# A change to a kernel

A Trainium2 kernel in raw Bass. Each change is traced through the code before it is run; then its result is given, and at the end why.

## The inputs

From the reference program:

~~~python
D_MODEL = 1024
BATCH = 1
SEQ = 256
DEPTH = 1
BRANCH_W = D_MODEL // 2
POOL_WINDOWS = (2, 4, 8, 16)
N_POOL_GROUPS = len(POOL_WINDOWS)
POOL_GROUP_W = BRANCH_W // N_POOL_GROUPS
DILATED_GROUPS = ((128, 1), (512, 4), (2048, 16))
N_ATT_GROUPS = len(DILATED_GROUPS)
HEAD_DIM = 64
HEADS_PER_GROUP = BRANCH_W // HEAD_DIM
N_ATT_HEADS = N_ATT_GROUPS * HEADS_PER_GROUP
QKV_W = N_ATT_HEADS * HEAD_DIM
Q_BLOCK = 128
NUM_BUCKETS = 32
MAX_DISTANCE = 1024
IN_W = 2 * BRANCH_W + 3 * QKV_W + BRANCH_W + 2 * D_MODEL
RMS_EPS = 1e-6
NEG_INF = -1e30
DEPTH_2 = 2
N_MIXERS = 2
N_CONV_LAYERS = (DEPTH_2 + N_MIXERS - 1) // N_MIXERS
N_ATTN_LAYERS = DEPTH_2 // N_MIXERS
CONV_WIDTH = 3
N_HEADS = 16
N_KV_HEADS = 4
HEAD_DIM_2 = D_MODEL // N_HEADS
GROUP = N_HEADS // N_KV_HEADS
WINDOW = 128
BLOCK = 128
NEG_INF_2 = -1e30
N_BUCKETS = 32
MAX_DISTANCE_2 = 128
PEER_HEADS = 8
N_KEYS = 128
N_EXPERTS = N_KEYS * N_KEYS
PEER_TOPK = 16
QUERY_DIM = 256
SUB_DIM = QUERY_DIM // 2
def setup_inputs(seed=0):
    out = dict(first_inputs(seed))
    for name, value in second_inputs(seed + 1).items():
        if name != "x":
            out[name + "_2"] = value
    return out
def setup_inputs(seed=0):
    import zlib
    import numpy as np
    out = dict(_drawn_inputs(seed))
    spreads = {}
    factors = {'b_gate': 8.0,
     'attn_norm_g_2': 8.0,
     'attn_sink_2': 8.0,
     'rel_bias_2': 8.0,
     'ffn_norm_g_2': 8.0,
     'peer_w_q_2': 3.716,
     'peer_subkeys_2': 3.732,
     'peer_u_2': 4.127,
     'peer_v_2': 3.7,
     'final_norm_g_2': 2.873}
    for name, (base, spread) in spreads.items():
        noise = np.random.default_rng([zlib.crc32(name.encode()), seed]).standard_normal(out[name].shape)
        drawn = base * np.exp(spread * noise) if base else spread * noise
        out[name] = __import__('jax').numpy.asarray(drawn.astype(out[name].dtype))
    for name, factor in factors.items():
        out[name] = (out[name] * factor).astype(out[name].dtype)
    return out
~~~

## The kernel

This version passes the check below. Parts that the changes do not touch are left out, as marked.

~~~python
from contextlib import ExitStack
import numpy as np
import concourse.bass as bass
from concourse import mybir
F32 = mybir.dt.float32
U32 = mybir.dt.uint32
ALU = mybir.AluOpType
ACT = mybir.ActivationFunctionType
AX_X = mybir.AxisListType.X
P = 128
SEQ = 256
D = 1024
TILES = SEQ // P
# ... lines 14 to 20 left out
NEWTON = (3.0, 12.0, 768.0)
BRANCH = 512
A_IN, A_GATE, Q1, K1, V1, B_GATE, G_LOG = 0, 512, 1024, 2560, 4096, 5632, 6144
GROUPS = ((128, 1), (512, 4), (2048, 16))
NG = len(GROUPS)
# ... lines 26 to 52 left out
C_ID, C_INV, C_IOTA = 0, 128, 1152
C_ALL = 1168
FILLS = ([0] + [1] * 12, [1] * 13, [1] * 12)
HEAD_W = NG * P
# ... lines 57 to 87 left out
    earlier = (UNITS * TOPK - turn + RING - 1) // RING if unit >= UNITS else 0
# ... lines 89 to 111 left out
def constants():
    c = np.zeros((P, C_ALL), np.float32)
    c[:, C_ID:C_ID + P] = np.eye(P)
    pos = np.arange(SEQ)
    for g in range(POOL_GROUPS):
        half = 1 << g
        count = np.minimum(pos + half - 1, SEQ - 1) - np.maximum(pos - half, 0) + 1
        c[:, C_INV + g * SEQ:C_INV + (g + 1) * SEQ] = np.float32(1) / count.astype(np.float32)
    c[:, C_IOTA:C_IOTA + TOPK] = np.arange(TOPK)
    return c
def build(nc, A, out):
    with ExitStack() as ctx:
        def sb(name, shape, dt=F32):
            return ctx.enter_context(nc.sbuf_tensor(name, shape, dt))
        def sem(name):
            return ctx.enter_context(nc.semaphore(name))
        ps = [ctx.enter_context(nc.psum_tensor(f"ps{i}", [P, 1024], F32)) for i in range(4)]
        psA, psB, psC, psD = ps
        wbuf = sb("wbuf", [P, 3, KC, 512])
        x = sb("x", [P, TILES, D])
        xn = sb("xn", [P, TILES, D])
        hT = sb("hT", [P, KC, SEQ])
        gain_row = sb("gain_row", [P, D])
        pf = sb("pf", [P, PF_ALL])
        const = sb("const", [P, C_ALL])
        sinks = sb("sinks", [P, HEADS2])
        sumsq = sb("sumsq", [P, TILES])
        meansq = sb("meansq", [P, TILES])
# ... lines 140 to 145 stand in the diff
        inv_count = const[:, C_INV:C_INV + 4 * SEQ].rearrange("p (g t) -> p g t", g=4)
        iota16 = const[:, C_IOTA:C_IOTA + TOPK]
        def at(first, *shape):
            n = int(np.prod(shape))
            v = arena[:, first:first + n]
            if len(shape) == 2:
                v = v.rearrange("p (a b) -> p a b", a=shape[0])
            elif len(shape) == 3:
                v = v.rearrange("p (a b c) -> p a b c", a=shape[0], b=shape[1])
            return v
        bias1 = at(0, TILES, HEADS1, ATT1)
        hT4 = at(6144, KC, TILES, 3 * CLASS)
        q1 = at(9216, NG, SEQ)
        k1 = at(9984, NG, SEQ)
        v1 = at(10752, TILES, NG * P)
        prob1 = at(11520, 4, ATT1)
        probT1 = at(13056, 4, 3, P)
        att1 = at(15360, TILES, BRANCH)
        hank0 = at(20480, HEADS1, REACH)
        hank4 = at(22544, HEADS1, 2, CLASS)
        raw = at(23568, KC, SEQ)
        row_diag = at(25616, TILES, P)
        ones = at(25872, P)
        root_row = at(26000, SEQ)
        row_diag2 = at(27392, P)
        ones2 = at(27520, P)
# ... lines 172 to 189 left out
        spare = const[:, C_INV:C_INV + 1024].rearrange("p (k c) -> p k c", k=2)
# ... lines 191 to 230 left out
        x_loaded = [sem(f"x_loaded{t}") for t in range(TILES)]
        const_loaded = sem("const_loaded")
        ident_loaded = sem("ident_loaded")
# ... lines 234 to 238 left out
        hank4_loaded = sem("hank4_loaded")
        hT4_done = sem("hT4_done")
        ones_ready = sem("ones_ready")
        roots_spread = sem("roots_spread")
        raw_act = sem("raw_act")
        raw_dve = sem("raw_dve")
        hT_scaled = sem("hT_scaled")
        first_landed = [sem(f"first_landed{g}") for g in range(NG)]
        bias2_loaded = [sem(f"bias2_loaded{t}") for t in range(TILES)]
        w4_landed = sem("w4_landed")
        wo2_landed = sem("wo2_landed")
        gain_loaded = sem("gain_loaded")
        subk_loaded = sem("subk_loaded")
        wpool_loaded = sem("wpool_loaded")
        w_landed = [sem(f"w_landed{b}") for b in range(3)]
        chunk_done = [sem(f"chunk_done{b}") for b in range(3)]
        sumsq_done = sem("sumsq_done")
        x_half = sem("x_half")
        sumsq_half = sem("sumsq_half")
        xn_half = sem("xn_half")
        out_half = sem("out_half")
        xn_done = sem("xn_done")
        half_turned = sem("half_turned")
        tile_turned = sem("tile_turned")
        tile_turned_act = sem("tile_turned_act")
        tile_turned_dve = sem("tile_turned_dve")
        dve_step = sem("dve_step")
# ... lines 266 to 271 stand in the diff
        exp1_done = sem("exp1_done")
        probT1_done = sem("probT1_done")
        probT1_copied = sem("probT1_copied")
        av1_done = sem("av1_done")
        att1_done = sem("att1_done")
        sig_done = sem("sig_done")
        gates_done = sem("gates_done")
        pooled_done = sem("pooled_done")
        mixed_done = sem("mixed_done")
        att1_turned = sem("att1_turned")
        ya_done = sem("ya_done")
        yb_done = sem("yb_done")
        merge_sig = sem("merge_sig")
        merged_done = sem("merged_done")
        x_added = sem("x_added")
        gc_copied = sem("gc_copied")
        conv_done = sem("conv_done")
        late_landed = [sem(f"late_landed{i}") for i in range(3)]
        near_done = sem("near_done")
        late_done = sem("late_done")
        edges_zero = sem("edges_zero")
        kv2_done = sem("kv2_done")
        k2_copied = sem("k2_copied")
        v2_copied = sem("v2_copied")
        q2_done = sem("q2_done")
        q2_copied = sem("q2_copied")
# ... lines 298 to 335 left out
        def cols(name, first):
            return A["blocks"][BLOCK_NAMES.index((name, first))].rearrange("p (k c) -> p k c", k=KC)
        def flat(b):
            return wbuf[:, b].rearrange("p k c -> p (k c)")
        def by_group(b):
            return flat(b)[:, 0:KC * HEAD_W].rearrange("p (g k c) -> p g k c", g=NG, k=KC)
        def by_chunk(b):
            return flat(b)[:, 0:KC * HEAD_W].rearrange("p (k c) -> p k c", k=KC)
        TURNED_TO = ((psA, psB), (psC, psD), (psD, psB), (psC, psD), (psA, psB))
        def bank1(u):
            return ps[2 + u // 2][:, (u % 2) * 512:(u % 2 + 1) * 512]
        def bank2(n, a):
            return (psB, psC)[n % 2][:, a * 512:(a + 1) * 512]
        def part_views(layer, part):
            h, t = part % PEER_HEADS, part // PEER_HEADS
            buf = (part - 1) % 2
            if part == 1 and layer:
                products, keyed = psA[:, 256:512], psA[:, 768:1024]
# ... lines 354 to 357 left out
        def first_views(layer):
            held, first = ((psD, 0), (psB, 384))[layer]
            return ([psA[:, m * 512:m * 512 + P] for m in range(2)], pqT[:, 1],
                    held[:].rearrange("p (a c) -> p a c", a=2)[:, :, first:first + P])
        def late_row(i, k):
            if i < 2 or k < 4:
                return late_w[i][:, k]
            return spare[:, k - 4] if k < 6 else spare2[:, k - 6]
        def near_columns(src, n):
            return src[:].rearrange("p (m t) -> p m t", m=4)[:, :, 0:n]
        def late_columns(i):
            return (psB[:, 0:512], psC[:, 512:1024], psB[:, 512:1024])[i].rearrange("p (m t) -> p m t", m=4)
        def tile_columns(n, t):
            return TURNED_TO[n][t][:].rearrange("p (c t) -> p c t", c=KC)
        block = ctx.enter_context(nc.Block())
        @block.sync
        def _(sp):
            def load_heads(i, b):
                sp.wait_ge(chunk_done[b], ONE + i)
                sp.dma_start(flat(b)[:, 0:KC * HEAD_W], A["heads"][i, b]).then_inc(w_landed[b], 16)
            def load_columns(h):
                half = slice(h * KC // 2, (h + 1) * KC // 2)
                sp.dma_start(hT[:, half], A["xT"][:, half]).then_inc(xT_loaded[h], 16)
            def load_first(g):
                sp.dma_start(flat(0)[:, g * KC * P:(g + 1) * KC * P], A["heads"][0, 0, :, g * KC * P:(g + 1) * KC * P])\
                    .then_inc(first_landed[g], 16)
            sp.dma_start(pf[:], A["pf"]).then_inc(param_loaded, 16)
            load_columns(0)
# ... lines 386 to 395 stand in the diff
            sp.dma_start(gain_row[:], A["final_gain"].partition_broadcast(P)).then_inc(gain_loaded, 16)
            for i in range(1, PAIRS1):
                for b in range(3):
                    load_heads(i, b)
            def load(b, use, src):
                if (b, use - 1) in FREED_BY:
                    reader, count = FREED_BY[b, use - 1]
                    sp.wait_ge({"queries": queries_done, "q2": q2_done, "kv2": kv2_done}[reader], count)
                else:
                    sp.wait_ge(chunk_done[b], ONE + done_value(b, use - 1))
                sp.dma_start(wbuf[:, b], src).then_inc(w_landed[b], 16)
            load(0, 4, cols("w_in", A_IN))
            load(1, 4, cols("w_in", A_GATE))
            load(2, 4, cols("w_in", B_GATE))
            for j in range(2):
                load(0, 5 + j, cols("w_in", G_LOG + j * 512))
                load(1, 5 + j, cols("w_in", G_LOG + D + j * 512))
                load(2, 5 + j, cols("w_proj", j * 512))
            load(0, 7, cols("w_out", 0))
            load(1, 7, cols("w_out", 512))
            load(2, 7, cols("conv_w_in", 2 * D))
            sp.wait_ge(mixed_done, 1)
            for i, first in enumerate((D, 2 * D)):
                sp.dma_start(late_w[i], cols("conv_w_in", first + 512)).then_inc(late_landed[i], 16)
            last_late = cols("conv_w_in", 512)
            sp.dma_start(late_w[2], last_late[:, 0:4]).then_inc(late_landed[2], 16)
# ... lines 422 to 425 left out
            sp.dma_start(subk, A["subk"][0].rearrange("p (c n) -> p c n", c=16)).then_inc(subk_loaded, 16)
            sp.dma_start(gain_row[:], A["ffn_norm_g_2"][0].partition_broadcast(P)).then_inc(gain_loaded, 16)
# ... lines 428 to 440 left out
            for c in range(2):
                sp.wait_ge(ring_free, RING + UNITS * TOPK - (2, 0)[c])
                sp.dma_start(wo2[c], cols("attn_w_o", c * 512)).then_inc(wo2_landed, 16)
            sp.dma_start(bias2[1][:, :, 0:SEQ], bass.AP(A["bias_rows2"].tensor, 0, [[1, P], [REL, HEADS2], [1, SEQ]])).then_inc(bias2_loaded[1], 16)
            sp.wait_ge(xn_done, step(3, 1))
            sp.dma_start(gain_row[:], A["ffn_norm_g_2"][1].partition_broadcast(P)).then_inc(gain_loaded, 16)
            sp.dma_start(last_gain, A["final_norm_g_2"].partition_broadcast(P)).then_inc(last_gain_loaded, 16)
            sp.wait_ge(keys_done, NPARTS)
            sp.dma_start(subk, A["subk"][1].rearrange("p (c n) -> p c n", c=16)).then_inc(subk_loaded, 16)
            load(*QUERY_FILLS[1][0], cols("peer_w_q1", 0))
            load(*OUT_FILL, cols("attn_w_o", 0))
            load(*QUERY_FILLS[1][1], cols("peer_w_q1", 512))
            sp.wait_ge(av2_done, 16)
            sp.dma_start(w4, cols("attn_w_o", 512)).then_inc(w4_landed, 16)
            load(*QUERY_FILLS[1][2], cols("peer_w_q1", 2 * 512))
            sp.wait_ge(out2_done, 1)
            sp.dma_start(w4, cols("peer_w_q1", 3 * 512)).then_inc(w4_landed, 16)
            sp.wait_ge(xn_done, step(6, 0))
            sp.dma_start(out[0:P], xn[:, 0]).then_inc(out_stored, 16)
            sp.wait_ge(xn_half, 1)
            sp.dma_start(out[P:2 * P, 0:512], xn[:, 1, 0:512]).then_inc(out_stored, 16)
            sp.wait_ge(xn_done, step(6, 1))
            sp.dma_start(out[P:2 * P, 512:D], xn[:, 1, 512:D]).then_inc(out_stored, 16)
            sp.wait_ge(out_stored, 48)
        @block.gpsimd
        def _(pool):
# ... lines 467 to 473 stand in the diff
                pool.dma_start(hank0[half], bass.AP(A["bias_rows1"].tensor, r, [[CLASSES, CLASS], [ROWS1, HEADS1], [1, REACH]]))\
                    .then_inc(hank0_loaded, 16)
            for r in range(2):
                half = slice(r * CLASS, (r + 1) * CLASS)
                for j in range(2):
                    pool.dma_start(hank4[half, :, j], bass.AP(A["bias_rows1"].tensor, REL + 2 * CLASS * (j ^ r),
                                                              [[1, CLASS], [ROWS1, HEADS1], [1, CLASS]])).then_inc(hank4_loaded, 16)
            nc.gpsimd.memset(uT[:], 0.0).then_inc(pads_zero, 1)
            pool.wait_ge(att1_done, 16)
            pool.dma_start(wpool, A["w_pool"][0].rearrange("g c d -> c g d")).then_inc(wpool_loaded, 16)
            pool.wait_ge(pooled_done, 1)
            nc.gpsimd.memset(cu[:], 0.0).then_inc(pads_zero, 1)
            def gathers(layer):
                if layer:
                    pool.wait_ge(x_added, 7)
                for unit in range(UNITS * layer, UNITS * (layer + 1)):
                    pool.wait_ge(expert_ready, unit + layer + (1 if unit == UNITS * layer else 2))
                    for g in range(UNIT_GROUPS):
                        if unit == UNITS * layer and g == UNIT_GROUPS // 2:
                            pool.wait_ge(expert_ready, unit + layer + 2)
                        for e in range(g * GROUP, (g + 1) * GROUP):
                            if unit == 0 and e in (3, 5, 7):
                                pool.wait_ge(late_done, e // 2)
                            if unit == 0 and e == 8:
                                pool.wait_ge(conv_done, 3)
                            if unit == UNITS and e == RING - 2:
# ... lines 500 to 502 left out
                            to, i = ring[:, place(unit, e)], apart_at(unit, e)
                            if i is None:
                                pool.indirect_dma_start(to, None, A[f"peer_uv{layer}"],
# ... lines 506 to 510 left out
                            halves = A[f"peer_uv{layer}"].rearrange("r (h d) -> (r h) d", h=2)
                            pool.indirect_dma_start(to[:, 0:D], None, halves, bass.IndirectOffsetOnAxis(ap=half_row[:, 0, i:i + 1], axis=0))\
                                .then_inc(half_landed[i], 16)
                            pool.indirect_dma_start(to[:, D:2 * D], None, halves, bass.IndirectOffsetOnAxis(ap=half_row[:, 1, i:i + 1], axis=0))\
                                .then_inc(landed[place(unit, e)], 16)
            gathers(0)
            pool.wait_ge(ring_free, RING + UNITS * TOPK - 5)
            pool.wait_ge(landed[place(UNITS - 1, TOPK - 2)], arrival(UNITS - 1, TOPK - 2))
            pool.dma_start(bias2[0][:, :, 0:SEQ], bass.AP(A["bias_rows2"].tensor, P, [[1, P], [REL, HEADS2], [1, SEQ]])).then_inc(bias2_loaded[0], 16)
            gathers(1)
        @block.scalar
        def _(act):
            def norm(k, t):
                nc.scalar.activation(xn[:, t], x[:, t], ACT.Square, accum_out=sumsq[:, t:t + 1]).then_inc(sumsq_done, 1)
            def norm_in_halves(layer):
                act.wait_ge(x_half, layer + 1)
                nc.scalar.activation(xn[:, 1, 0:512], x[:, 1, 0:512], ACT.Square, accum_out=small[:, 56:57]).then_inc(sumsq_half, 1)
                if layer == 0:
                    act.wait_ge(half_turned, 1)
                    for c in range(4):
                        last = nc.scalar.activation(hT[:, c, P:SEQ], tile_columns(3, 1)[:, c], ACT.Copy,
                                                    scale=pf[:, PF_ATT + c:PF_ATT + c + 1])
                    last.then_inc(tile_turned_act, 1)
                act.wait_ge(x_added, (6, 10)[layer])
                nc.scalar.activation(xn[:, 1, 512:D], x[:, 1, 512:D], ACT.Square, accum_out=sumsq[:, 1:2]).then_inc(sumsq_done, 1)
            def turned_out(n, t, gain):
                act.wait_ge(tile_turned, 2 * n + t - 1)
                src, to = tile_columns(n, t), slice(t * P, (t + 1) * P)
                if gain is None:
                    last = nc.scalar.activation(hT[:, 0:4, to], src[:, 0:4], ACT.Copy)
                else:
# ... lines 542 to 547 stand in the diff
                nc.scalar.activation(raw[:, c], hT[:, c], ACT.Copy, scale=pf[:, PF_NORM + c:PF_NORM + c + 1]).then_inc(raw_act, 1)
            act.wait_ge(xT_loaded[1], 16)
            for c in range(KC // 2, KC, 2):
                nc.scalar.activation(raw[:, c], hT[:, c], ACT.Copy, scale=pf[:, PF_NORM + c:PF_NORM + c + 1]).then_inc(raw_act, 1)
            for t in range(TILES):
                act.wait_ge(x_loaded[t], 16)
                norm(0, t)
            for i in range(PAIRS1):
                if i:
                    act.wait_ge(chunk_done[0], ONE + i + 1)
                    act.wait_ge(sc1_done, 4 * i)
                    nc.scalar.activation(q1.rearrange("p g (r a) -> p g r a", r=CLASSES),
                                         by_class(psA[:, 0:NG * SEQ].rearrange("p (g t) -> p g t", g=NG)), ACT.Copy,
                                         scale=HD ** -0.5).then_inc(q1_copied, 1)
                    act.wait_ge(chunk_done[1], ONE + i + 1)
                    nc.scalar.activation(k1.rearrange("p g (r a) -> p g r a", r=CLASSES),
                                         by_class(psB[:, 0:NG * SEQ].rearrange("p (g t) -> p g t", g=NG)), ACT.Copy)\
                        .then_inc(k1_copied, 1)
                for u in range(4):
                    act.wait_ge(max1_done, 4 * i + u + 1)
                    if i:
                        act.wait_ge(probT1_done, 4 * (i - 1) + u + 1)
                    nc.scalar.activation(prob1[:, u], bank1(u)[:, 0:ATT1], ACT.Exp, bias=small[:, u:u + 1], scale=-1.0,
                                         accum_out=small[:, 4 + u:5 + u]).then_inc(exp1_done, 1)
                act.wait_ge(chunk_done[2], ONE + i + 1)
                if i:
                    act.wait_ge(av1_done, 4 * i)
                lower, upper = slice(0, CLASS), slice(CLASS, P)
                halves = psB[:].rearrange("p (t c) -> p t c", t=TILES)
                nc.scalar.activation(v1[lower], halves[lower, :, 0:NG * P], ACT.Copy)
# ... lines 578 to 580 left out
            for n, (b, src, dst) in enumerate(((1, psB, sig_a), (2, psC, sig_b))):
                act.wait_ge(chunk_done[b], ONE + 5)
                nc.scalar.activation(dst, src[:], ACT.Sigmoid).then_inc(sig_done, 1)
            for j in range(2):
                act.wait_ge(merged_done, j) if j else act.wait_ge(gates_done, 2)
                for n, (b, src, dst) in ((1, (1, psB, sig_b)), (0, (0, psA, sig_a))):
# ... lines 587 to 599 left out
            nc.scalar.activation(gate_c, psB[:].rearrange("p (m t) -> p m t", m=4), ACT.Copy).then_inc(gc_copied, 1)
# ... lines 601 to 603 left out
            def softmax_exp(unit):
                act.wait_ge(topk_done, unit + (ONE + 1))
                scale = 1.0 if unit % UNITS else rinv[:, 0:1]
                nc.scalar.activation(gate_e, sel_v, ACT.Exp, bias=small[:, 8:9], scale=scale,
                                     accum_out=small[:, 9:10]).then_inc(gate_exp, 1)
            def first_queries_out(layer):
                q = NPARTS * layer
                products, turned, _ = first_views(layer)
# ... lines 612 to 617 left out
            def first_scores_out(layer):
                _, _, keyed = first_views(layer)
                act.wait_ge(first_lists_read, layer + 1)
                nc.scalar.activation(scores[:, 0, 0:2], keyed, ACT.Copy).then_inc(scores_ready, 1)
            def queries_out(layer, part):
                q = NPARTS * layer + part
                products, turned, _, _ = part_views(layer, part)
# ... lines 625 to 628 left out
            def scores_out(layer, part):
                q = NPARTS * layer + part
                _, _, keyed, kept = part_views(layer, part)
# ... lines 632 to 637 left out
            def keys_out(t):
                to = slice(t * P, (t + 1) * P)
                act.wait_ge(kv2_done, 2 * t + 1)
                nc.scalar.activation(kT2[:, :, to], psA[:, 0:2 * P].rearrange("p (c t) -> p c t", c=2), ACT.Copy).then_inc(k2_copied, 1)
            def values_out(t):
                act.wait_ge(kv2_done, 2 * t + 2)
                if t == 0:
                    nc.scalar.activation(v2[:, t], psA[:, 512:768], ACT.Copy).then_inc(v2_copied, 1)
                else:
                    act.wait_ge(xn_done, step(4, 1))
                    nc.scalar.activation(v2[:, t], psA[:, 512:768], ACT.Copy, scale=rinv[:, 1:2]).then_inc(v2_copied, 1)
            def peer(layer):
# ... lines 650 to 709 left out
                if layer == 0:
                    nc.scalar.activation(small[:, 60:61], ident[:, 0:1], ACT.Exp)
# ... lines 712 to 720 left out
            def attend(t):
# ... lines 722 to 726 left out
                def exp(n, a):
                    at_col = 2 * (n % 4) + a
                    act.wait_ge(max2_done, 2 * n + a + 1)
                    nc.scalar.activation(prob2[:, n % 3, a], prob2[:, n % 3, a], ACT.Exp, scale=-1.0,
                                         bias=small[:, 16 + at_col:17 + at_col],
                                         accum_out=small[:, 24 + at_col:25 + at_col]).then_inc(exp2_done, 1)
                for p in range(8 + 2):
                    if p >= 2:
                        copy_probs(8 * t + p - 2)
                    if t == 1 and p == 8:
                        nc.scalar.activation(small[:, 61:62], ident[:, 0:1], ACT.Gelu)
# ... lines 738 to 759 left out
        def _(pe):
# ... lines 761 to 771 left out
                pe.wait_ge(tile_turned_dve, 2 * n + t - 1)
            def tile_product(dst, b, m, t):
                for k in range(KC):
                    last = mm(dst[:, m * SEQ + t * P:m * SEQ + (t + 1) * P], wbuf[:, b, k, m * P:(m + 1) * P],
                              hT[:, k, t * P:(t + 1) * P], start=(k == 0), stop=(k == KC - 1))
                return last
            def mixer(n, t, j, src, halves=None, first=0, count=KC):
                b, use = MIXER_FILLS[n][j]
                pe.wait_ge(w_landed[b], landed_value(b, use))
                for k in range(first, first + count):
                    if halves is not None and k in (0, KC // 2):
                        pe.wait_ge(halves, 1 if k == 0 else 2)
                    last = mm(ps[t][:, j * 512:(j + 1) * 512], src[:, k, t * P:(t + 1) * P], wbuf[:, b, k],
                              start=(k == 0), stop=(k == KC - 1), skip_group_check=count < KC)
                if first + count < KC:
                    return
                if t == 1:
                    last.then_inc(chunk_done[b], 1)
                elif j == 1:
                    last.then_inc(mixer_out, 1)
            def columns(dst, b, use, src=hT, k0=0, k1=KC, count=True):
                pe.wait_ge(w_landed[b], landed_value(b, use))
                for m in range(4):
                    for k in range(k0, k1):
                        last = mm(dst[:, m * SEQ:(m + 1) * SEQ], wbuf[:, b, k, m * P:(m + 1) * P], src[:, k - k0],
                                  start=(k == k0), stop=(k == k1 - 1))
# ... lines 798 to 804 stand in the diff
                for g in range(NG):
# ... lines 806 to 811 stand in the diff
                    pe.wait_ge(first_landed[g], 16)
                    for k in range(KC):
                        if g == 0:
                            pe.wait_ge(raw_dve if k % 2 else raw_act, k // 2 + 1)
                        last = mm(psA[:, g * SEQ:(g + 1) * SEQ], by_group(0)[:, g, k], raw[:, k],
                                  start=(k == 0), stop=(k == KC - 1))
                last.then_inc(chunk_done[0], 1)
                pe.wait_ge(xn_done, step(0, 1))
                for t in range(TILES):
                    spread = mm(psD[:, 512 + t * P:512 + (t + 1) * P], ones, row_diag[:, t], start=True, stop=True)
                spread.then_inc(roots_spread, 1)
            def project_values(i):
                pe.wait_ge(w_landed[2], landed_value(2, i))
                pe.wait_ge(k1_copied, i + 1)
                pe.wait_ge(hT4_done, 1)
                for t in range(TILES):
                    for first, cols_of in ((0, slice(0, 2 * P)), (CLASS, slice(2 * P, 3 * P))):
                        for k in range(KC):
                            last = mm(psB[:, t * 512 + cols_of.start:t * 512 + cols_of.stop], hT4[:, k, t, first:first + P],
                                      by_chunk(2)[:, k, cols_of], start=(k == 0), stop=(k == KC - 1))
                last.then_inc(chunk_done[2], 1)
            def scores_of(i, t):
                for a in range(2):
                    if i:
                        pe.wait_ge(att1_done, 4 * (i - 1) + 2 * t + a + 1)
                for a in range(2):
                    rows = slice(HD * a, HD * a + HD)
                    mm(bank1(2 * t + a)[:, 0:SEQ], q1[rows, 0, t * P:(t + 1) * P], k1[rows, 0], start=True, stop=True)
                for r in range(2):
                    for j in range(2):
                        g, own = 1 + (j ^ r), slice((2 * t + r) * CLASS, (2 * t + r + 1) * CLASS)
                        for a in range(2):
                            rows = slice(HD * a, HD * a + HD)
                            last = mm(bank1(2 * t + a)[r * CLASS:(r + 1) * CLASS, SEQ + j * CLASS:SEQ + (j + 1) * CLASS],
                                      q1[rows, g, own], k1[rows, g, own], start=True, stop=True)
# ... lines 847 to 876 left out
            for i in range(PAIRS1):
                if i == 0:
                    first_queries()
                    project(psB, 1, 0, raw)
                else:
                    if i == 1:
                        pe.wait_ge(hT_scaled, 1)
                    project(psA, 0, i)
                    pe.wait_ge(v1_copied, i)
                    project(psB, 1, i)
                pe.wait_ge(q1_copied, i + 1)
                if i:
                    attended(i - 1, psA)
                pe.wait_ge(k1_copied, i + 1)
# ... lines 891 to 896 left out
            columns(psA, 0, 4)
            attended(PAIRS1 - 1, psB)
            times_v(PAIRS1 - 1, 3)
            pe.wait_ge(probT1_copied, 4 * PAIRS1)
            columns(psB, 1, 4)
# ... lines 902 to 909 left out
            for g in range(POOL_GROUPS):
                last = mm(psA[:, g * SEQ:(g + 1) * SEQ], wpool[:, g], pooled[:, g], start=True, stop=True)
            last.then_inc(mixed_done, 1)
            for j in range(2):
# ... lines 914 to 917 left out
                columns(psB, 1, 5 + j)
                if j == 0:
                    pe.wait_ge(ya_done, 1)
                columns(psA, 0, 5 + j)
# ... lines 922 to 925 left out
                columns(psC, 2, 5 + j, src=yaT, k0=0, k1=4, count=False)
                columns(psD, 2, 5 + j, src=ybT, k0=4, k1=8)
# ... lines 928 to 939 left out
            conv_columns(0, psA, 0, range(4))
            pe.wait_ge(x_added, 2)
            conv_columns(1, psB, 0, range(3))
            pe.wait_ge(xn_done, step(2, 1))
            turn(1, 1, xn)
            conv_columns(1, psB, 0, range(3, 4))
            turned_in(1, 1)
            conv_columns(0, psA, 1, range(4)).then_inc(chunk_done[0], 1)
            conv_columns(1, psB, 1, range(4)).then_inc(chunk_done[1], 1)
# ... lines 949 to 967 left out
            near(2, psB, P)
# ... lines 969 to 976 left out
            def query_product(to, layer, part, m, first=0, end=KC):
                t, col = part // PEER_HEADS, (2 * (part % 2) + m) * P
                w = query_weights(layer, part)
                for k in range(first, end):
                    last = mm(to, w[:, k, col:col + P], hT[:, k, t * P:(t + 1) * P], start=(k == 0), stop=(k == KC - 1))
                return last
            def queries(layer, part, m):
                q = NPARTS * layer + part
                products, _, _, _ = part_views(layer, part)
# ... lines 986 to 992 left out
            def keys(layer, part):
                q = NPARTS * layer + part
                _, turned, keyed, _ = part_views(layer, part)
# ... lines 996 to 1014 left out
            def tile_keys(t, c, first=0, end=KC):
                b = KV_FILL[0]
                for k in range(first, end):
                    last = mm(psA[:, c * P:(c + 1) * P], wbuf[:, b, k, c * P:(c + 1) * P], hT[:, k, t * P:(t + 1) * P],
# ... lines 1019 to 1021 left out
            def tile_values(t, first=0, end=KC):
                b = KV_FILL[0]
                for k in range(first, end):
                    last = mm(psA[:, 512:768], hT[:, k, t * P:(t + 1) * P], wbuf[:, b, k, 256:512], start=(k == 0), stop=(k == KC - 1))
# ... lines 1026 to 1090 left out
            def peer(layer):
                base = UNITS * layer
                def weighted(unit, t, g):
                    n = unit * UNIT_GROUPS + g
                    for e in range(g * GROUP, (g + 1) * GROUP):
                        if apart_at(unit, e) is not None:
# ... lines 1097 to 1175 left out
            pe.wait_ge(ones_ready, 2)
            pe.wait_ge(xn_done, step(4, 1))
            mm(psA[:, 768:896], ones2, row_diag2, start=True, stop=True).then_inc(roots_spread, 1)
# ... lines 1179 to 1204 left out
        def _(dve):
# ... lines 1206 to 1218 left out
            def root_of(k, t, halves=None):
                m, y, z = meansq[:, t:t + 1], root[:, t:t + 1], rinv[:, t:t + 1]
                if halves is None:
                    dve.wait_ge(sumsq_done, step(k, t))
                    link(nc.vector.tensor_scalar(m, sumsq[:, t:t + 1], -UP / D, -UP * EPS, ALU.mult, ALU.add))
                else:
                    dve.wait_ge(sumsq_half, halves + 1)
                    link(nc.vector.tensor_scalar(small[:, 57:58], small[:, 56:57], -UP / D, -UP * EPS, ALU.mult, ALU.add))
                    dve.wait_ge(sumsq_done, step(k, t))
                    link(nc.vector.scalar_tensor_tensor(out=m, in0=sumsq[:, t:t + 1], scalar=-UP / D, in1=small[:, 57:58],
# ... lines 1229 to 1231 left out
                for n, three in enumerate(NEWTON):
                    to = z if n == len(NEWTON) - 1 else y
                    link(nc.vector.scalar_tensor_tensor(out=z, in0=y, scalar=m, in1=y, op0=ALU.mult, op1=ALU.mult))
                    link(nc.vector.scalar_tensor_tensor(out=to, in0=z, scalar=three, in1=y, op0=ALU.add, op1=ALU.mult))
            def scaled(t, gains, dst, halves=None):
                z = rinv[:, t:t + 1]
                if dst is None:
# ... lines 1239 to 1243 left out
                elif gains is not None:
                    dve.wait_ge(gain_loaded, 16 * gains)
                for part in (slice(0, D),) if halves is None else (slice(0, 512), slice(512, D)):
                    if gains is None:
# ... lines 1248 to 1257 left out
            def turned_out(n, t, gain):
                dve.wait_ge(tile_turned, 2 * n + t - 1)
                src, to = tile_columns(n, t), slice(t * P, (t + 1) * P)
                if gain is None:
                    last = nc.vector.tensor_copy(hT[:, 4:8, to], src[:, 4:8])
                elif n in (2, 4):
                    gains = pf[:, gain + 4:gain + 8].unsqueeze(2).to_broadcast([P, 4, P])
                    last = nc.vector.tensor_tensor(hT[:, 4:8, to], src[:, 4:8], gains, ALU.mult)
                else:
                    for c in range(4, 8):
                        last = nc.vector.tensor_scalar(hT[:, c, to], src[:, c], pf[:, gain + c:gain + c + 1], None, ALU.mult)
                last.then_inc(tile_turned_dve, 1)
            def residual(n, t):
                if t == 0:
                    dve.wait_ge(mixer_out, n + 1)
                elif n < 2:
                    for b, use in MIXER_FILLS[n]:
                        dve.wait_ge(chunk_done[b], ONE + use + 1)
                else:
                    dve.wait_ge(chunk_done[OUT_FILL[0]], ONE + done_value(*OUT_FILL))
                    dve.wait_ge(out2_done, 1)
                nc.vector.tensor_tensor(x[:, t], ps[t][:], x[:, t], ALU.add).then_inc(x_added, 1)
            nc.vector.memset(ones, 1.0).then_inc(ones_ready, 1)
            dve.wait_ge(param_loaded, 16)
            for c in range(1, KC, 2):
                dve.wait_ge(xT_loaded[c // 4], 16)
                nc.vector.tensor_scalar(raw[:, c], hT[:, c], pf[:, PF_NORM + c:PF_NORM + c + 1], None, ALU.mult).then_inc(raw_dve, 1)
# ... lines 1285 to 1292 stand in the diff
                                                          op0=ALU.mult, op1=ALU.mult)
                return last
            dve.wait_ge(raw_act, KC // 2)
            dve.wait_ge(raw_dve, KC // 2)
            dve.wait_ge(roots_spread, 1)
# ... lines 1298 to 1312 stand in the diff
                nc.vector.tensor_copy(bias1[:, t, :, 0:SEQ].rearrange("p h (r a) -> p h r a", r=CLASSES), back)
            dve.wait_ge(hank4_loaded, 64)
            for t in range(TILES):
                last = nc.vector.tensor_copy(bias1[:, t, :, SEQ:ATT1].rearrange("p h (j a) -> p h j a", j=2), hank4[:, :, :, ::-1])
            link(last)
            def row_max(i, u):
                t, a = u // 2, u % 2
                dve.wait_ge(sc1_done, 4 * i + 2 * t + 2)
                nc.vector.tensor_tensor_reduce(out=bank1(u)[:, 0:ATT1], in0=bank1(u)[:, 0:ATT1], in1=bias1[:, t, 2 * i + a],
                                               scale=-1.0, scalar=-LOWEST, op0=ALU.add, op1=ALU.min,
                                               accum_out=small[:, u:u + 1]).then_inc(max1_done, 1)
            def copy_probs(i, u, turned):
                dve.wait_ge(probT1_done, 4 * i + u + 1)
                if i:
                    dve.wait_ge(av1_done, 4 * (i - 1) + u + 1)
                nc.vector.tensor_copy(probT1[:, u], turned[:, (u % 2) * 512:(u % 2) * 512 + ATT1].rearrange("p (m t) -> p m t", m=3))\
                    .then_inc(probT1_copied, 1)
            def output(i, u):
                t, a = u // 2, u % 2
                link(nc.vector.reciprocal(small[:, 10 + u:11 + u], small[:, 4 + u:5 + u]))
                dve.wait_ge(av1_done, 4 * i + u + 1)
                nc.vector.tensor_scalar(att1[:, t, i * P + a * HD:i * P + a * HD + HD], bank1(u)[:, ATT1:ATT1 + HD],
                                        small[:, 10 + u:11 + u], None, ALU.mult).then_inc(att1_done, 1)
            def attended(i, turned):
                copy_probs(i, 0, turned)
                copy_probs(i, 1, turned)
# ... lines 1339 to 1344 left out
            for i in range(PAIRS1):
                if i:
                    attended(i - 1, psA)
                for u in range(4):
                    row_max(i, u)
            attended(PAIRS1 - 1, psB)
# ... lines 1351 to 1353 left out
            link(nc.vector.tensor_copy(uT[:, :, PAD:PAD + SEQ], psA[:].rearrange("p (g t) -> p g t", g=4)))
# ... lines 1355 to 1368 left out
            nc.vector.tensor_tensor(gate_a, psB[:], sig_a, ALU.mult).then_inc(gates_done, 1)
# ... lines 1370 to 1377 left out
            for g in range(POOL_GROUPS):
                last = nc.vector.scalar_tensor_tensor(out=yaT[:, g], in0=psA[:, g * SEQ:(g + 1) * SEQ],
# ... lines 1380 to 1412 left out
            nc.vector.tensor_tensor(cT[:, 0:4], psA[:].rearrange("p (m t) -> p m t", m=4), cacc[:], ALU.mult).then_inc(conv_done, 1)
# ... lines 1414 to 1419 left out
            nc.vector.tensor_tensor(cT[:, 4:8, 0:P], near_columns(psB, P), cacc[:, :, 0:P], ALU.mult).then_inc(conv_done, 1)
# ... lines 1421 to 1428 left out
            def peer(layer, attend=None):
# ... lines 1430 to 1438 left out
                def first_lists():
                    _, _, keyed = first_views(layer)
# ... lines 1441 to 1465 left out
                def first_largest():
                    nc.vector.tensor_scalar(small[:, 8:9], sel_v[:, 0:1], rinv[:, 0:1], -1.0, ALU.mult, ALU.mult).then_inc(topk_done, 1)
                def largest_sum():
                    nc.vector.tensor_scalar(small[:, 8:9], sel_v[:, 0:1], -1.0, None, ALU.mult).then_inc(topk_done, 1)
# ... lines 1470 to 1534 left out
                def gates(v):
                    unit = base + v
                    dve.wait_ge(gate_exp, unit + 1)
                    link(nc.vector.reciprocal(small[:, 14:15], small[:, 9:10]))
                    nc.vector.tensor_scalar(gate[:, unit % 2], gate_e, small[:, 14:15], None, ALU.mult).then_inc(gate_ready, 1)
# ... lines 1540 to 1543 left out
                def dots(v, g):
                    unit = base + v
                    for e in range(g * GROUP, (g + 1) * GROUP):
                        if apart_at(unit, e) is None:
# ... lines 1548 to 1559 left out
                def tile_out():
                    dve.wait_ge(ring_free, RING + TOPK * (base + PEER_HEADS))
                    nc.vector.tensor_tensor(x[:, 0], psA[:], x[:, 0], ALU.add).then_inc(x_added, 1)
# ... lines 1563 to 1587 left out
                for n in range(UNITS * UNIT_GROUPS):
# ... lines 1589 to 1607 left out
                    if layer == 0:
                        if n == TURNED2_AT:
                            turned_out(3, 0, PF_ATT)
                        if n == Q2_OUT_AT:
                            queries2_out(0, 0, psC)
                            nc.vector.memset(ones2, 1.0).then_inc(ones_ready, 1)
                dve.wait_ge(out_half, layer + 1)
                nc.vector.tensor_tensor(x[:, 1, 0:512], psB[:, 0:512], x[:, 1, 0:512], ALU.add).then_inc(x_half, 1)
                dve.wait_ge(ring_free, RING + TOPK * (base + UNITS))
                nc.vector.tensor_tensor(x[:, 1, 512:D], psB[:, 512:D], x[:, 1, 512:D], ALU.add).then_inc(x_added, 1)
                if layer:
                    norm(6, 1, 4, xn, halves=1)
            def queries2_out(t, c, src):
                dve.wait_ge(q2_done, 2 * t + c + 1)
                rows = src[:, c * 512:(c + 1) * 512].rearrange("p (j t) -> p j t", j=4)
                to = qT[:, 4 * c:4 * c + 4, t * P:(t + 1) * P]
                if t == 0:
                    nc.vector.tensor_scalar(to, rows[:, :, ::-1], HD ** -0.5, None, ALU.mult).then_inc(q2_copied, 1)
                else:
                    nc.vector.scalar_tensor_tensor(out=to, in0=rows[:, :, ::-1], scalar=HD ** -0.5,
                                                   in1=root_row2[:, ::-1].unsqueeze(1).to_broadcast([P, 4, P]),
                                                   op0=ALU.mult, op1=ALU.mult).then_inc(q2_copied, 1)
            def attend(t):
                def row_max(n, a):
# ... lines 1632 to 1636 left out
                    nc.vector.tensor_tensor_reduce(out=prob2[:, n % 3, a], in0=bank2(n, a)[:, 0:BIAS2],
                                                   in1=bias2[t][:, 8 * (p // 4) + 4 * a + p % 4], scale=-1.0, scalar=-LOWEST,
                                                   op0=ALU.add, op1=ALU.min, accum_out=small[:, 16 + at_col:17 + at_col])\
                        .then_inc(max2_done, 1)
                def normalise(n):
                    first = 2 * (n % 4)
                    dve.wait_ge(exp2_done, 2 * n + 2)
                    link(nc.vector.reciprocal(small[:, 32 + first:34 + first], small[:, 24 + first:26 + first]))
                    for a in range(2):
                        last = nc.vector.tensor_scalar(prob2[:, n % 3, a, 0:SEQ], prob2[:, n % 3, a, 0:SEQ],
                                                       small[:, 32 + first + a:33 + first + a], None, ALU.mult)
# ... lines 1648 to 1670 left out
            for held in (psB, psC):
# ... lines 1672 to 1675 left out
            link(nc.vector.tensor_copy(root_row2, psA[:, 768:896]))
            dve.wait_ge(kv2_done, 3)
            nc.vector.tensor_tensor(kT2[:, :, P:SEQ], psA[:, 0:2 * P].rearrange("p (c t) -> p c t", c=2),
# ... lines 1679 to 1681 left out
def kernel(**inputs):
    import concourse.bacc as bacc
    from concourse.bass_utils import run_bass_kernel_spmd
    def raw(name):
# ... lines 1686 to 1688 left out
    arrays = {n: raw(n) for n in ("x", "w_pool", "final_gain", "attn_sink_2", "ffn_norm_g_2", "final_norm_g_2")}
    for layer in range(2):
        arrays[f"peer_uv{layer}"] = np.concatenate([raw("peer_u_2")[layer], raw("peer_v_2")[layer]], axis=1)
    qkv, wo = raw("attn_w_qkv_2")[0], raw("attn_w_o_2")[0]
# ... lines 1693 to 1697 left out
    w_in = chunks(raw("w_in")[0])
    sources = {"w_in": w_in, "w_proj": chunks(np.concatenate([raw("w_proj_a")[0], raw("w_proj_b")[0]], axis=0)),
               "w_out": chunks(raw("w_out")[0]), "conv_w_in": chunks(raw("conv_w_in_2")[0]), "conv_w_out": chunks(raw("conv_w_out_2")[0]),
               "peer_w_q0": chunks(raw("peer_w_q_2")[0]), "peer_w_q1": chunks(raw("peer_w_q_2")[1]),
# ... lines 1702 to 1704 left out
    for i in range(PAIRS1):
        for first in (Q1, K1, V1):
            by_groups = np.stack([w_in[:, :, first + g * 512 + i * P:first + g * 512 + (i + 1) * P] for g in range(NG)], axis=1)
            heads.append((by_groups if first != V1 else by_groups.transpose(0, 2, 1, 3)).reshape(P, KC * HEAD_W))
    arrays["heads"] = np.stack(heads).reshape(PAIRS1, 3, P, KC * HEAD_W)
    arrays["subk"] = np.ascontiguousarray(raw("peer_subkeys_2").transpose(0, 4, 1, 2, 3).reshape(2, P, 16 * NKEYS))
    arrays["pf"] = np.concatenate([feature_columns(raw(n)) for n in (
        "norm_gain", "conv_norm_g_2", "attn_norm_g_2", "pool_scale", "b_gate", "conv_w_2", "ffn_norm_g_2")], axis=1)
    arrays["const"] = constants()
    classes1, classes2 = bias_classes()
    arrays["bias_rows1"] = np.ascontiguousarray(np.concatenate([
        bias_rows(raw("rel_bias")[:, n * HEADS1:(n + 1) * HEADS1], classes1[n]) for n in range(NG)], axis=1))
    arrays["bias_rows2"] = np.ascontiguousarray(bias_rows(raw("rel_bias_2"), classes2))
    arrays["xT"] = np.ascontiguousarray(raw("x")[0].T.reshape(KC, P, SEQ).transpose(1, 0, 2))
# ... lines 1719 to 1725 left out
~~~

## The check

Each version is built for the chip and then run in the instruction-level simulator with its race detector on. The run must end, and the outputs must be finite and agree with the reference within bounds. A version can fail by a data race, a semaphore race, a deadlock, NaN or inf, wrong values, a read of memory that it has not written, or a refusal by the build. The simulator fills memory that was never written with NaN and refuses most reads of bytes that still belong to an earlier tile.

## Change 1, to the kernel above

~~~diff
--- before.py
+++ after.py
@@ -140,6 +140,7 @@
         root = sb("root", [P, TILES])
         rinv = sb("rinv", [P, TILES])
         small = sb("small", [P, 64])
+        sb("before_ring", [P, 120])
         arena = sb("arena", [P, 32128])
         ident = const[:, C_ID:C_ID + P]
         last_gain = const[:, C_INV:C_INV + D]
@@ -266,6 +267,7 @@
         act_step = sem("act_step")
         q1_copied = sem("q1_copied")
         k1_copied = sem("k1_copied")
+        first_group_done = sem("first_group_done")
         v1_copied = sem("v1_copied")
         sc1_done = sem("sc1_done")
         max1_done = sem("max1_done")
@@ -386,10 +388,10 @@
             load_first(0)
             load_columns(1)
             load_first(1)
+            sp.dma_start(const[:, C_ID:C_ID + P], A["const"][:, C_ID:C_ID + P]).then_inc(ident_loaded, 16)
             for t in range(TILES):
                 sp.dma_start(x[:, t], A["x"][0, t * P:(t + 1) * P]).then_inc(x_loaded[t], 16)
             load_first(2)
-            sp.dma_start(const[:, C_ID:C_ID + P], A["const"][:, C_ID:C_ID + P]).then_inc(ident_loaded, 16)
             load_heads(0, 1)
             load_heads(0, 2)
             sp.dma_start(const[:, C_INV:C_ALL], A["const"][:, C_INV:C_ALL]).then_inc(const_loaded, 16)
@@ -467,7 +469,7 @@
             for s in counts_from_one:
                 pool.sem_inc(s, ONE)
             pool.sem_inc(ring_free, RING)
-            pool.wait_ge(ident_loaded, 16)
+            pool.wait_ge(x_loaded[1], 16)
             pool.dma_start(sinks[:], A["attn_sink_2"][0].partition_broadcast(P)).then_inc(sinks_loaded, 16)
             for r in range(2):
                 half = slice(r * CLASS, (r + 1) * CLASS)
@@ -542,6 +544,8 @@
                     for c in range(4):
                         last = nc.scalar.activation(hT[:, c, to], src[:, c], ACT.Copy, scale=pf[:, gain + c:gain + c + 1])
                 last.then_inc(tile_turned_act, 1)
+            act.wait_ge(ones_ready, 1)
+            nc.scalar.activation(small[:, 62:63], ones[:, 0:1], ACT.Square)
             act.wait_ge(param_loaded, 16)
             act.wait_ge(xT_loaded[0], 16)
             for c in range(0, KC // 2, 2):
@@ -798,7 +802,7 @@
                 if count:
                     last.then_inc(chunk_done[b], 1)
             pe.wait_ge(ones_ready, 1)
-            for _ in range(10):
+            for _ in range(12):
                 mm(psD[:, 0:P], ones, ones, start=True, stop=True)
             def project(dst, b, i, src=hT):
                 pe.wait_ge(w_landed[b], landed_value(b, i))
@@ -806,6 +810,8 @@
                     for k in range(KC):
                         last = mm(dst[:, g * SEQ:(g + 1) * SEQ], by_group(b)[:, g, k], src[:, k],
                                   start=(k == 0), stop=(k == KC - 1))
+                    if src is raw and g < NG - 1:
+                        last.then_inc(first_group_done, 1)
                 last.then_inc(chunk_done[b], 1)
             def first_queries():
                 for g in range(NG):
@@ -1285,8 +1291,8 @@
             dve.wait_ge(ident_loaded, 16)
             for t in range(TILES):
                 norm(0, t, None, None)
-            def scaled_out(to, src):
-                for g in range(NG):
+            def scaled_out(to, src, groups):
+                for g in groups:
                     last = nc.vector.scalar_tensor_tensor(out=to[:, g].rearrange("p (r a) -> p r a", r=CLASSES),
                                                           in0=src[:, g * SEQ:(g + 1) * SEQ].rearrange("p (a r) -> p r a", r=CLASSES),
                                                           scalar=HD ** -0.5 if to is q1 else 1.0, in1=root_row.rearrange("p (a r) -> p r a", r=CLASSES),
@@ -1298,15 +1304,18 @@
             link(nc.vector.tensor_copy(root_row, psD[:, 512:512 + SEQ]))
             nc.vector.tensor_tensor(hT[:], raw, root_row.unsqueeze(1).to_broadcast([P, KC, SEQ]), ALU.mult).then_inc(hT_scaled, 1)
             dve.wait_ge(chunk_done[0], ONE + 1)
-            scaled_out(q1, psA).then_inc(q1_copied, 1)
+            scaled_out(q1, psA, range(NG)).then_inc(q1_copied, 1)
             dve.wait_ge(hT_scaled, 1)
             classes = by_class(hT)
             for t in range(TILES):
                 nc.vector.tensor_copy(hT4[:, :, t, 0:P].rearrange("p k (r a) -> p k r a", r=2), classes[:, :, 2 * t:2 * t + 2])
                 last = nc.vector.tensor_copy(hT4[:, :, t, P:3 * CLASS], classes[:, :, 2 * t])
             last.then_inc(hT4_done, 1)
+            for g in range(NG - 1):
+                dve.wait_ge(first_group_done, g + 1)
+                scaled_out(k1, psB, (g,))
             dve.wait_ge(chunk_done[1], ONE + 1)
-            scaled_out(k1, psB).then_inc(k1_copied, 1)
+            scaled_out(k1, psB, (NG - 1,)).then_inc(k1_copied, 1)
             dve.wait_ge(hank0_loaded, 32)
             for t in range(TILES):
                 back = by_class(hank0[:, :, 2 * t:2 * t + SEQ][:, :, ::-1])
~~~

### Trace

1. Hunks in order.
- H1: new SBUF tensor `before_ring`, [128, 120] fp32, allocated before `arena`, never accessed.
- H2: new semaphore `first_group_done`.
- H3: the `ident` load moves ahead of the two `x` loads on the SP queue; it still increments `ident_loaded` by 16.
- H4: Pool's first wait changes from `ident_loaded >= 16` to `x_loaded[1] >= 16`.
- H5: ACT waits `ones_ready >= 1`, then a `Square` reads `ones[:, 0:1]` and writes `small[:, 62:63]`.
- H6: warm-up matmuls into `psD[:, 0:128]` go from 10 to 12.
- H7: `project` increments `first_group_done` after groups 0 and 1 when `src is raw`.
- H8: `scaled_out` takes a list of groups.
- H9: the q1 call passes `range(NG)`; the k1 copy out of `psB` is split into g = 0, 1 (behind `first_group_done`) and g = 2 (behind `chunk_done[1]`).

2. H1, space per partition. Does 480 more bytes overflow SBUF? KC is 8, since `xT` is D = 1024 reshaped to (KC, 128, SEQ). In fp32 words: wbuf 3·8·512 = 12288, x 2048, xn 2048, hT 2048, gain_row 1024, const 1168, small 64, arena 32128, four [P, 2] tensors 8, before_ring 120. The sum is 52944 words = 211776 bytes. HEADS2 is 16 by the reference's N_HEADS, which adds 64 bytes: 211840. The Trainium skill, "SBUF — State Buffer", gives 224 KiB less 16 KiB scratch, about 208 KiB, or about 212,800 bytes. That leaves about 1,000 bytes for `pf` and padding. `pf` concatenates norm_gain (8 columns), conv_norm_g_2 (8), attn_norm_g_2 (8), pool_scale (4), b_gate (16), conv_w_2 (24), ffn_norm_g_2 (16), about 84 words = 336 bytes by the reference's widths. Total about 212176, which is about 600 bytes under. `PF_ALL` and any padding are left out, so this fit is likely but narrow.

3. H3 and H4. Did the old `ident_loaded` wait order anything Pool touches? After it Pool writes `sinks`, `hank0`, `hank4` by DMA from DRAM and does `memset(uT)`. None reads `ident`. These are first writes to those regions at kernel start: `hank0` is arena 20480 onward, `hank4` 22544 to 23568, and `raw` begins at 23568. `x_loaded[1]` gets one increment of 16 from one DMA, so the new wait has a single source. DVE keeps `dve.wait_ge(ident_loaded, 16)` before `norm(0, t, None, None)`. SP issues these loads without waits, so no cycle forms.

4. H5, the read. `ones` is written by `nc.vector.memset(ones, 1.0).then_inc(ones_ready, 1)`, the first DVE instruction, and ACT waits for value 1. Can the second increment (`memset(ones2 ...)`) meet that wait instead? It comes from the same engine much later, after work that depends on ACT results issued after this wait, such as `dve.wait_ge(raw_act, KC // 2)`. Only the first memset can satisfy it.

5. H5, the write. `small[:, 62:63]` is fp32 SBUF, legal for ACT. Printed users of `small` are columns 0 to 15, 16 to 39, 56, 57, 60, 61; column 62 appears in none. The ACT neighbours write `raw[:, c]` and `xn`, disjoint from it. Later reuse of the arena bytes under `ones` follows PE and DVE work that waits on `raw_act`, incremented by later ACT instructions.

6. H6. Each extra matmul has `start=True, stop=True` into bank 0 of `psD`, read by nobody at that time. `spread` writes `psD[:, 512:768]`, the other bank. Two more identical matmuls alter no value that is read.

7. H7, semaphore values. `src is raw` holds only for `project(psB, 1, 0, raw)` at i = 0. g = 0 ends with increment to 1, g = 1 to 2; g = 2 carries only `chunk_done[1]`. Each increment sits on a different matmul, so no instruction carries two. DVE waits for 1 and then 2, both from PE in program order. The counts match and no wait is unmet.

8. H7 and H9, PSUM banks. `psB` is [128, 1024] fp32, 4 KiB per partition, two banks of 512 columns. With SEQ = 256 the groups land as follows:
- g = 0: `psB[:, 0:256]`, first bank.
- g = 1: `psB[:, 256:512]`, first bank.
- g = 2: `psB[:, 512:768]`, second bank.
All outputs span 128 partitions, so every quadrant is written.

9. Trip g = 0 on DVE: `dve.wait_ge(first_group_done, 1)` then `scaled_out(k1, psB, (0,))` reads `psB[:, 0:256]`. What does PE do after that increment? The `project` loop goes directly to the eight matmuls of g = 1, `mm(dst[:, 256:512], ...)`, with no wait between: the only wait in `project` is `pe.wait_ge(w_landed[b], ...)` at its top. The DVE read is ordered after g = 0's last matmul only. The g = 1 matmuls are ordered after no DVE instruction that includes this read; PE's next wait on DVE is `pe.wait_ge(q1_copied, i + 1)`, after the whole projection. Is DVE held by something that implies g = 1 has finished? Its earlier waits on PE are `roots_spread >= 1` and `chunk_done[0] >= ONE + 1`, both incremented in `first_queries()`, before `project`; `hT_scaled` is its own. None covers g = 1. So a DVE read and PE writes of the first bank of `psB`, same quadrants, have no order either way. The Trainium skill, "PSUM — Partial Sum Buffer", states that two engines on one bank and quadrant collide even at disjoint columns, and that guarding must be by bank, not by address. This is an unordered bank conflict.

10. Trip g = 1: wait for value 2, read `psB[:, 256:512]` in the first bank. PE then writes g = 2 into the second bank. Different banks, so this trip is clean. Trip g = 2 waits `chunk_done[1] >= ONE + 1`, after all matmuls, and is clean too.

11. Values in the accumulation. g = 1's `start=True` clears the written-bits of the first bank, not the data, and g = 0's group is finished by then. The data of g = 0 stay intact apart from the collision.

12. `k1_copied` is incremented by the g = 2 copy alone, while PE then reads `k1[rows, 0]` and reuses `psB` in `project_values`. The three copies run on DVE's in-order queue and write disjoint slices of `k1`. The same last-only increment stood in the old `scaled_out` return, and here the g = 2 instruction follows the other two on a strict FIFO engine. The old writes of `k1` had no earlier readers at i = 0. The q1 call with `range(NG)` emits the same three instructions as before.

13. Weighing. The SBUF total of step 2 appears to fit, with unseen padding as the residual risk of a refusal, which would come first. The conflict of step 9 follows from the semaphores alone: nothing orders DVE's read of `psB[:, 0:256]` against PE's writes to `psB[:, 256:512]`, on any schedule. In time, DVE may arrive late, after the q1 and hT4 copies, so a detector that looks only at bytes or at actual overlap could let it through. The forecast is a data race, a PSUM bank conflict on the first bank of `psB`.

Verdict before the run: it fails with a data race (chance of passing: 24 in 100).

### Result

The version failed with a data race.

~~~text
PsumBankConflict: PSUM bank conflict (core 0): DVE READ(ps1) and the earlier PE WRITE(ps1) both use PSUM bank 2, partitions 0-31, and nothing orders them: the earlier instruction is PE instruction #54 and engine DVE is only synchronized with PE instructions through #46.
Prior Instruction I-5794 :  PE Matmult out=[dt.float32@ps1_set+256:[[1024, 128], [1, 256]]] in=[dt.float32@arena_set+25360:[[32128, 128], [1, 256]], dt.float32@wbuf_set+6016:[[12288, 128], [1, 128]]] start_tensor_calc=False stop_tensor_calc=True tile_size=(128, 128) tile_position=(0, 0)  update:S[first_group_done]++1
Current Instruction I-10060 : DVE TensorScalarPtr wait:S[first_group_done]>=1 out=[dt.float32@arena_set+9984:[[32128, 128], [1, 256]]] in=[dt.float32@ps1_set:[[1024, 128], [1, 4], [4, 64]], 1, dt.float32@arena_set+26000:[[32128, 128], [1, 4], [4, 64]]] op0=AluOpType.mult reverse0=False op1=AluOpType.mult reverse1=False apply_transpose=False is_tensor_scalar_addr=False is_scalar_tensor_tensor=True is_tensor_tensor_scan=False negate_second_output=False 
~~~

## Trying a fix

Step 9 found this. `ps1` is `psB`, and bank 2 is its first bank. The DVE read waits for `first_group_done` at 1, PE #46. PE #54, eight matmuls later, ends g = 1 at `ps1_set+256` in that bank. The repair needs both groups finished before the first copy.

~~~diff
--- before.py
+++ after.py
@@ -1313,5 +1313,5 @@
             last.then_inc(hT4_done, 1)
             for g in range(NG - 1):
-                dve.wait_ge(first_group_done, g + 1)
+                dve.wait_ge(first_group_done, NG - 1)
                 scaled_out(k1, psB, (g,))
             dve.wait_ge(chunk_done[1], ONE + 1)
~~~

`NG - 1` is 2, exactly the number of increments PE gives, so the wait is met and covers every write to the first bank. The g = 2 matmuls use the other bank, so the two early copies stay ahead of `chunk_done[1]`. PE needs nothing from DVE inside `project`, so no deadlock is added. What remains is a second fault hidden behind the first, such as a left-out user of `small[:, 62:63]`; the space total already passed the build. Chance of passing: 91 in 100.

The patched version passed the check.

The pass confirms that with both copies behind value 2 no bank conflict remains and no second fault shows; a chip did not run it. The patch cures the fault. Finishing both groups before the first copy is not the only repair: a wait on PE for the copy of group 0 before the matmuls of group 1 would order the bank too. The patch gives up copying group 0 during group 1's matmuls, the overlap that conflicted, and keeps both copies free to run beside group 2. The loop's second wait is now redundant but harmless. The other hunks passed together and were not tested alone.

## Why change 1 failed

The deciding rule is from the Trainium skill, "PSUM — Partial Sum Buffer": two engines on one bank and quadrant collide whatever the addresses, so a guard has to cover every access to that bank and quadrant, not only the bytes read. Before the change, `dve.wait_ge(chunk_done[1], ONE + 1)` held all three copies until every matmul into `psB` had finished.

A chip would be harmed if the two overlap in time: that page reports status 1004 and wrong read data (not run).

The trace in hindsight. Step 9 decided it, on the bank map of step 8, and the message names the pair it found. Step 5 has one slip: it counts column 15 of `small` among the printed users, and no printed line uses that column.

Step 2 rested on left-out lines (`PF_ALL`, `HEADS2`, padding) and guessed widths for `pf`; step 5 rested on the printed users of `small` only. The failing run settles both doubts of step 13: the build fit in SBUF, and the detector goes by ordering per bank, not by bytes. The patched version bears out step 10: a read of the first bank ordered only after group 1, with group 2 writing the second bank, raised no conflict in the simulator.

To carry over. When a PSUM evacuation is split to start before a projection ends, map each group's columns to 512-column fp32 banks, and check that every matmul that writes the same bank and quadrant, in whatever columns, is ordered either before the early read or after it.
